# A change to a kernel

A Trainium2 kernel in Tile. Each change is traced through the code before it is run; then its result is given, and at the end why.

## The inputs

From the reference program:

~~~python
D_MODEL = 1024
BATCH = 1
SEQ = 256
DEPTH = 2
CHUNK = 64
QBLOCK = 64
N_EVEN = (DEPTH + 1) // 2
N_ODD = DEPTH // 2
A_HEADS = 8
A_HEAD_DIM = 64
A_WIDTH = A_HEADS * A_HEAD_DIM
IDX_HEADS = 16
IDX_DIM = 64
TOPK_MAX = 256
REL_BUCKETS = 32
REL_MAX_DIST = 128
B_GROUPS = 8
B_GROUP_DIM = 64
B_WIDTH = B_GROUPS * B_GROUP_DIM
B_CHUNK = 128
C_HEADS = 8
C_KEY_DIM = 128
C_VAL_DIM = 128
C_WIDTH = C_HEADS * C_VAL_DIM
D_FF = 2816
CONV_WIDTH = 3
EPS = 1e-6
AB_SPLITS = (A_WIDTH, A_WIDTH, A_WIDTH, IDX_HEADS * IDX_DIM, IDX_DIM, IDX_HEADS, B_WIDTH, B_WIDTH)
AB_IN = sum(AB_SPLITS)
C_SPLITS = (C_HEADS * C_KEY_DIM, C_HEADS * C_KEY_DIM, C_WIDTH, C_WIDTH)
C_IN = sum(C_SPLITS)
F32 = jnp.float32
DEPTH_2 = 1
DELTA_HEAD_DIM = 128
DELTA_WIDTH = D_MODEL // 2
N_DELTA_HEADS = DELTA_WIDTH // DELTA_HEAD_DIM
SHORT_CONV = 5
POOL_WINDOWS = (2, 4, 8, 16)
N_POOL_GROUPS = len(POOL_WINDOWS)
POOL_WIDTH = D_MODEL - DELTA_WIDTH
POOL_GROUP_DIM = POOL_WIDTH // N_POOL_GROUPS
def setup_inputs(seed=0):
    out = dict(first_inputs(seed))
    for name, value in second_inputs(seed + 1).items():
        if name != "x":
            out[name + "_2"] = value
    return out
def setup_inputs(seed=0):
    import zlib
    import numpy as np
    out = dict(_drawn_inputs(seed))
    spreads = {}
    factors = {'ab_b_s': 4.099,
     'norm_mix_w_2': 3.061,
     'head_norm_w_2': 6.738,
     'pool_scale_2': 3.982,
     'norm_ffn_w_2': 4.169,
     'norm_final_w_2': 2.833}
    for name, (base, spread) in spreads.items():
        noise = np.random.default_rng([zlib.crc32(name.encode()), seed]).standard_normal(out[name].shape)
        drawn = base * np.exp(spread * noise) if base else spread * noise
        out[name] = __import__('jax').numpy.asarray(drawn.astype(out[name].dtype))
    for name, factor in factors.items():
        out[name] = (out[name] * factor).astype(out[name].dtype)
    return out
~~~

## The kernel

This version passes the check below. Parts that the changes do not touch are left out, as marked.

~~~python
from contextlib import ExitStack
import numpy as np
import concourse.bass as bass
import concourse.tile as tile
from concourse import mybir
F32 = mybir.dt.float32
F32R = mybir.dt.float32r
U8 = mybir.dt.uint8
AF = mybir.ActivationFunctionType
OP = mybir.AluOpType
AX = mybir.AxisListType
PSUM = bass.MemoryType.PSUM
DRAM = bass.MemoryType.DRAM
D = 1024
S = 256
# ... lines 16 to 20 left out
NE = 16
CAP = 32
def constants():
# ... lines 24 to 47 left out
    rows = np.concatenate([np.concatenate(inv), (t % 64 != 0).astype(np.float32), np.arange(CAP) + 1.0]).astype(np.float32)[None, :]
    return {"c_base": base, "c_levels": levels, "c_onehot": onehot, "c_rows": rows}
class Kernel:
    def __init__(self, ctx, tc, I, out, dbg=None, stop=99):
        self.tc, self.nc, self.I, self.out, self.dbg, self.stop = tc, tc.nc, I, out, dbg, stop
        self.ctx = ctx
        tp = lambda **k: ctx.enter_context(tc.tile_pool(**k))
# ... lines 55 to 57 left out
        self.rawp = tp(name="raw", bufs=5)
# ... lines 59 to 65 left out
    def acc(self):
        return self.psA.tile([128, 512], F32, name="acc")
    def mm(self):
        return self.psM.tile([128, 512], F32, name="mm")
    def tp(self):
        return self.psT.tile([128, 512], F32, name="tp")
    def load(self, tile_ap, src):
        self.nc.sync.dma_start(tile_ap, src)
    def param(self, tile_ap, src):
        self.nc.gpsimd.dma_start(tile_ap, src)
    def row_bc(self, src_row, n, parts=128):
        return bass.AP(tensor=src_row.tensor, offset=src_row.offset, ap=[[0, parts], [1, n]])
    def gains(self):
        I = self.I
        rows = (I["mix_norm"][0:1, :], I["ffn_norm"][0:1, :], I["mix_norm"][1:2, :], I["ffn_norm"][1:2, :],
# ... lines 81 to 89 left out
    def plan(self):
        I, u = self.I, []
# ... lines 92 to 96 left out
        def rows(w2, c0, order=(0, 2, 4, 6)):
            for k0 in order[::2]:
                b = self.blk(w2, k0, 4, c0, 512)
                u.extend((b, k, k + 2, 0, 512) for k in (0, 2))
# ... lines 101 to 108 left out
        def ffn(l):
            wu, wd = I["ffn_w_up"][l], I["ffn_w_down"][l]
# ... lines 111 to 147 left out
        (on[0] if on else self.low).tensor_tensor(lv, v, hv.bitcast(F32), op=OP.subtract)
# ... lines 149 to 175 left out
        self.nc.vector.tensor_tensor(l, src, h.bitcast(F32), op=OP.subtract)
# ... lines 177 to 195 left out
    def formA(self, ps, x, k0, first, last, final=False):
# ... lines 197 to 219 left out
    def transposes(self, parts, ident=None, bank=None):
# ... lines 221 to 225 left out
    def rstd(self, ss, scale, n, name="rstd"):
        r = self.sm.tile([128, n], F32, name=f"{name}{n}")
        self.nc.gpsimd.tensor_scalar(r, ss, scale, EPS, op0=OP.mult, op1=OP.add)
# ... lines 229 to 239 left out
    def squares(self, t, c, hs, junk, gain=None):
        nc, gp, sm = self.nc, self.nc.gpsimd, self.rates
        two = gain is not None
# ... lines 243 to 247 left out
        nc.scalar.activation(junk, hs, AF.Square, scale=1.0 / 32, accum_out=m[0])
# ... lines 249 to 253 left out
        if two:
            hs = hg
        self.rows[t, c] = hs
        if t in self.means and t < self.ahead_rows and self.g is not None:
# ... lines 258 to 262 left out
        a = self.means.pop(t)
        def rate(x, y):
# ... lines 265 to 268 left out
        if two:
# ... lines 270 to 272 left out
            self.r[1, t] = rate(v, m[1])
            self.late_rates.append((t, a[0], m[0]))
            if t:
                for i, x, y in self.late_rates:
                    self.r[0, i] = rate(x, y)
        else:
            self.r[0, t] = rate(a[0], m[0])
    def gained(self, t):
        self.xg[t] = self.spl.tile([128, D], F32, name="xn", bufs=2)
        for q in range(2):
            cs = slice(q * 512, q * 512 + 512)
            self.nc.vector.tensor_tensor(self.xg[t][:, cs], self.rows[t, q], self.g[:, cs], op=OP.mult)
    def first_gains(self):
        nc = self.nc
        ones = self.row[:, D:D + 128]
# ... lines 288 to 293 left out
    def first_turned(self, g):
        nc = self.nc
        xn = [self.spl.tile([128, D], F32, name="xn", bufs=2) for _ in range(2)]
        half = lambda t, q: xn[t][:, q * 512:q * 512 + 512]
# ... lines 298 to 303 left out
        def turned(t, q):
            p = self.transposes([half(t, q)[:, j * 128:(j + 1) * 128] for j in range(4)], bank=self.acc() if q else None)
# ... lines 306 to 308 left out
            late.append((a, b, pv))
# ... lines 310 to 327 left out
    def keep_warm(self, n):
        p = self.tp()
        for _ in range(n):
            self.nc.tensor.matmul(p[:, :128], self.ident, self.ident, start=True, stop=True)
    def normT(self, i=0, between=()):
        nc = self.nc
        xn = [self.xg.pop(t) if t in self.xg else None for t in range(2)]
        ready = [x is not None for x in xn]
        xh, xl = self.xT()
        late = []
        def low():
            a, b, p = late.pop(0)
            self.nc.vector.tensor_tensor(b, p, a.bitcast(F32), op=OP.subtract)
        for t, q in ((0, 0), (0, 1), (1, 0), (1, 1)):
            c = slice(q * 512, q * 512 + 512)
            if xn[t] is None:
                xn[t] = self.spl.tile([128, D], F32, name="xn", bufs=2)
            half = xn[t][:, c]
            if ready[t]:
                nc.vector.tensor_scalar(half, half, self.r[i, t], None, op0=OP.mult)
            else:
                nc.vector.scalar_tensor_tensor(half, self.rows[t, q], self.r[i, t], self.g[:, c], op0=OP.mult, op1=OP.mult)
# ... lines 350 to 352 left out
            p = self.transposes([xn[t][:, (4 * q + j) * 128:(4 * q + j + 1) * 128] for j in range(4)],
# ... lines 354 to 358 left out
            late.append((a, b, pv))
        while late:
# ... lines 361 to 363 left out
    def out_steps(self, y, segs):
        ps, seen, out = {}, {}, []
        def step(c, k0, i, last):
            if c not in ps:
                ps[c] = [self.acc(), self.acc()]
            self.formA(ps[c], y[k0], i, c not in seen, last, last and len(ps) == 2 and c == segs[-1][0])
            seen[c] = True
            if last:
                for t in range(2):
                    self.add_h(t, c, ps[c][t])
        for n, (c, k0) in enumerate(segs):
            final = all(a != c for a, _ in segs[n + 1:])
            for i in (0, 2):
                out.append(lambda c=c, k0=k0, i=i, last=final and i == 2: step(c, k0, i, last))
        return out
    @staticmethod
    def halves(a, b, later):
        x = "" if len(a.shape) == 2 else " n"
        v = a.rearrange(f"p{x} (m b) -> p{x} m b", b=b)
        s = slice(b // 2, b) if later else slice(0, b // 2)
        return v[:, :, s] if len(a.shape) == 2 else v[:, :, :, s]
    @staticmethod
    def weave(main, side, rest=0):
        n, m, done = len(main), len(side), 0
        for i, f in enumerate(main):
            f()
            want = min(m, m * (i + 1) // (n - rest))
            while done < want:
                side[done]()
# ... lines 393 to 405 left out
    def along(main, side):
        for i, f in enumerate(main):
            f()
            for g, *a in side.get(i, ()):
                g(*a)
    def setup(self):
        nc, I, per = self.nc, self.I, self.per
        self.row = self.rawp.tile([128, 2048], F32, name="w")
        self.load(self.row[:32, :D], self.row_bc(I["mix_norm"][0:1, :], D, 32))
        nc.vector.memset(self.row[32:64, :D], 0.0)
        nc.gpsimd.memset(self.row[64:, :D], 0.0)
        self.h = per.tile([128, 2, D], F32, name="h")
        for t in range(2):
            for c in range(2):
                self.load(self.half(t, c), I["x"][0, t * 128:(t + 1) * 128, c * 512:(c + 1) * 512])
        self.ident = per.tile([128, 128], F32, name="ident")
        self.load(self.ident, I["c_base"][:, :128])
        self.gain_rows, self.gain_at = [None], 1
        self.means, self.r, self.rows, self.xg, self.rate_h, self.late_rates = {}, {}, {}, {}, None, []
        self.mhalf = per.tile([128, 32], F32, name="mhalf")
        nc.gpsimd.memset(self.mhalf, -0.5)
    def params(self, pool):
        nc, I, per = self.nc, self.I, self.par
        stage = pool.tile([128, 16, 128], F32, name="yb")[:44]
        rows = lambda a: a.rearrange("(a b) -> a b", b=128)
        for l in range(2):
            self.param(stage[:, 4 * l:4 * l + 3, :], I["ffn_conv_w"][l].rearrange("i (a b) -> a i b", b=128))
            self.param(stage[:, 4 * l + 3, :], rows(I["ffn_conv_b"][l]))
        self.param(stage[:12, 8:13, :], I["conv_w_2"][0].rearrange("i (a b) -> a i b", b=128))
        self.param(stage[:4, 13, :], rows(I["pool_scale_2"][0]))
        self.param(stage[:16, 14, :], I["hgrn_lb"].rearrange("l (h d) -> (l h) d", d=128))
        bc = lambda name, row, n: self.row_param(per.tile([128, n], F32, name=name), row, n)
        self.ghd = bc("ghd", I["c_out_norm"], 128)
        self.iota = self.row_param(self.per.tile([128, CAP], F32, name="iota"), I["c_rows"][:, 64 + S:], CAP)
        self.dtb = per.tile([128, 2, 4], F32, name="dtb")
        self.nea = per.tile([128, 2, 4], F32, name="nea")
        for i, n in enumerate(("fwd", "bwd")):
            self.row_param(self.dtb[:, i, :], I[f"dt_bias_{n}_2"], 4)
            self.row_param(self.nea[:, i, :], I[f"a_log_{n}_2"], 4)
# ... lines 445 to 454 stand in the diff
            nc.gpsimd.tensor_tensor(self.group, self.group, self.ident[:, 32 * i:32 * i + NE], op=OP.add)
        self.cw = [per.tile([128, 4, 44], F32, name=f"cw{l}") for l in range(2)]
        self.cw2 = per.tile([128, 5, 12], F32, name="cw2")
        self.psc = per.tile([128, 4], F32, name="psc")
        self.lb = per.tile([128, 2, 8], F32, name="lb")
# ... lines 460 to 463 left out
        def first():
            p = self.transposes([stage[:12, 8 + i, :] for i in range(4)])
            nc.vector.tensor_copy(self.cw2[:, 0:4, :], four(p)[:, :, :12])
        def second():
# ... lines 468 to 471 left out
            nc.vector.tensor_tensor(self.rw, self.rw, self.gT[:, :, None].to_broadcast([128, 8, 2 * NE]), op=OP.mult)
        return [lambda: conv(0), lambda: conv(1), first, second]
    def row_param(self, dst, row, n):
        self.param(dst, self.row_bc(row[0:1, :], n))
        return dst
    def load_rest(self):
        nc, I = self.nc, self.I
        base = self.late.tile([128, 256], F32, name="base2")
        self.load(base, I["c_base"][:, 128:])
# ... lines 481 to 483 left out
        t = self.rawp.tile([128, 2048], F32, name="w")[:, :15 * 128]
        self.load(t, I["c_levels"])
# ... lines 486 to 510 left out
    def mixer_ab(self):
        nc, I, sm = self.nc, self.I, self.sm
        with ExitStack() as st:
            sp = st.enter_context(self.tc.tile_pool(name="s1", bufs=1))
# ... lines 515 to 524 left out
            self.param(relb, I["rel_bias"])
            self.param(onehot, I["c_onehot"])
            for t in range(2):
                for c in range(2):
                    self.squares(t, c, self.half(t, c), self.acc())
            x = self.first_turned(g)
            self.param(gk, self.row_bc(I["ab_idx_k_norm"][0:1, :], 64))
            self.param(gm, self.row_bc(I["ab_gmlp_norm"][0:1, :], 512))
            self.param(ws, I["ab_w_s"][0].rearrange("g i j -> i g j"))
            self.param(bsr, I["ab_b_s"][0])
# ... lines 535 to 545 left out
            def bias_rows():
                self.load(bias, bass.AP(tensor=sc.tensor, offset=sc.offset + 127, ap=[[383, 128], [129 * 384, 8], [1, S]]))
# ... lines 548 to 579 left out
            def copied(name, dst, scale=1.0):
                def done(m, p):
                    d, e = dst[:, m - 1:m + 1, :], self.on(f"{name}{m // 2}")
                    if e is nc.scalar:
                        e.activation(d, p, AF.Copy, scale=scale)
                    else:
                        e.tensor_scalar(d, p, scale, None, op0=OP.mult)
                return done
            def pairs(n, done):
                hold = []
                def step(m):
                    if m % 2 == 0:
                        hold.append(self.mm())
                    p = hold[-1]
                    self.formB(p[:, (m % 2) * S:(m % 2 + 1) * S], x)
                    if m % 2 == 1:
                        done(m, p.rearrange("p (a c) -> p a c", a=2))
                return [lambda m=m: step(m) for m in range(n)]
            iq = [sp.tile([128, 8, S], F32R, name="b8", bufs=4) for _ in range(2)]
# ... lines 599 to 606 left out
            def scores(t, h0, per):
                W = 128 * (t + 1)
                pp = [self.tp(), self.tp()]
# ... lines 610 to 680 left out
            def turn(t, q):
# ... lines 682 to 699 left out
            gv = self.spl.tile([128, D], F32, name="xn", bufs=2).rearrange("p (t c) -> p t c", t=2)
            gu = self.spl.tile([128, D], F32, name="xn", bufs=2).rearrange("p (t c) -> p t c", t=2)
# ... lines 702 to 759 left out
    def ffn(self, l):
        nc, I, sm = self.nc, self.I, self.sm
        wu, wd = I["ffn_w_up"][l], I["ffn_w_down"][l]
        with ExitStack() as st:
# ... lines 764 to 782 left out
            def down(j, gg):
                wh, wl = [a[:, 0, :].rearrange("p (c n) -> p c n", c=2) for a in self.take(1, D, j == NJ - 1)]
                for t in range(2):
                    a = gg[0][:, t * 128:(t + 1) * 128]
                    b = gg[1][:, t * 128:(t + 1) * 128]
                    for c in range(2):
                        o = ps[c][t]
                        nc.tensor.matmul(o, a, wh[:, c, :], start=False, stop=False)
                        nc.tensor.matmul(o, a, wl[:, c, :], start=False, stop=False)
                        nc.tensor.matmul(o, b, wh[:, c, :], start=False, stop=j == NJ - 1)
# ... lines 793 to 823 left out
    def mixer_c(self):
        nc, I, sm = self.nc, self.I, self.sm
        with ExitStack() as st:
            sp = st.enter_context(self.tc.tile_pool(name="s3", bufs=1))
            wk = st.enter_context(self.tc.tile_pool(name="s3w", bufs=2))
            gco, rst = self.ghd, self.row_param(sp.tile([128, S], F32, name="rst"), I["c_rows"][:, 64:], S)
            at = sp.tile([128, 8, 2, 128], F32, name="at")
# ... lines 831 to 842 left out
            two = lambda p: p.rearrange("p (a c) -> p a c", a=2)
# ... lines 844 to 853 left out
            def pairs(done):
                hold = []
                def step(m):
                    if m % 2 == 0:
                        hold.append(self.mm())
                    p = hold[-1]
                    self.formB(p[:, (m % 2) * S:(m % 2 + 1) * S], x)
                    if m % 2 == 1:
                        done(m, p)
                return [lambda m=m: step(m) for m in range(8)]
# ... lines 864 to 883 left out
            def level(hp, li):
                b2, k2, q2 = heads(hp)
                n = 9 * hp + li
                B = 2 << li
# ... lines 888 to 901 left out
            def products(hp, a, b, mask, B=None):
# ... lines 903 to 910 left out
                src = p[:, :4 * n].rearrange("p (a c) -> p a c", a=4)
                if B:
                    src = src.rearrange("p a (m c) -> p a m c", c=B // 2)
                nc.vector.copy_predicated(part(at[:, 2 * hp:2 * hp + 2].rearrange("p h t c -> p (h t) c")),
                                          part(self.levels[:, mask:mask + 1, :].to_broadcast([128, 4, 128])), src)
            def chunk_ends(hp):
# ... lines 917 to 923 left out
                last = c64(b2)[:, :, 63:64]
# ... lines 925 to 963 left out
                ov = self.spl.tile([128, D], F32, name="xn", bufs=2)[:, :512]
# ... lines 965 to 1008 left out
    def mixer_d(self):
        nc, I, sm = self.nc, self.I, self.sm
        with ExitStack() as st:
            sp = st.enter_context(self.tc.tile_pool(name="s5", bufs=1))
            wk = st.enter_context(self.tc.tile_pool(name="s5w", bufs=2))
            self.x_stack.close()
            places = self.raw("a", 2)
            both = [p.tile([128, n], F32, name="w") for p, n in zip(places, (4096, 2048))]
            systems = [b[:, c:c + 2048].rearrange("p (n h c) -> p n h c", n=4, h=4) for b, c in ((both[0], 0), (both[0], 2048), (both[1], 0))]
            dp = self.xtp = self.x_stack.enter_context(self.tc.tile_pool(name="s5d", bufs=1, side="right"))
# ... lines 1019 to 1035 left out
            def qkv(first, dst):
# ... lines 1037 to 1041 left out
                def step(m):
                    if m == 0:
                        dst.append((sp if first == 8 else dp).tile([128, 4, S], F32, name=f"qkv{first}"))
# ... lines 1045 to 1171 left out
            def product(a, b):
                p = self.acc()
# ... lines 1174 to 1177 left out
            def level(n):
                li, g = 1 + n // 4, groups[n % 4]
                d, t = g
                part = lambda a: self.halves(a, 2 << li, d == 0)
                mask = li if d == 0 else 7 + li
                cc, uc, tb, _ = [T[g][:, i].rearrange("p (h c) -> p h c", h=4) for i in range(4)]
                h16 = lambda p: p[:, :64].rearrange("p (h c) -> p h c", h=4)
                def first():
                    W1[g] = wk.tile([128, 2, 4, 64], F32, name="W1", bufs=3)[:, 0]
                    if li < 5:
                        p = self.acc()
# ... lines 1189 to 1196 left out
                def second():
                    if li < 5:
                        p = self.acc()
                        for i in range(4):
                            nc.tensor.matmul(p[32 * i:32 * i + 32, :64], tb[:, i, :], W1[g][:, i], start=True, stop=True)
                        src = h16(p)
                        b = 2 << li
                        both = lambda a: part(a).rearrange("p h (k m) c -> p h k m c", k=4)
                        nc.vector.copy_predicated(both(U[g]), both(lvl(mask)), src.rearrange("p h (m c) -> p h m c", c=b // 2)[
                            :, :, None].to_broadcast([128, 4, 4, 32 // b, b // 2]))
                        if li < 4:
                            nc.vector.copy_predicated(part(uc), part(lvl32(mask)), src.rearrange("p h (m c) -> p h m c", c=b // 2))
                        return
                    p = product(T[g], W1[g])
                    src = p[:, :256].rearrange("p (h m c) -> p h m c", h=4, c=1 << li)
                    nc.vector.copy_predicated(part(U[g]), part(lvl(mask)), src)
# ... lines 1213 to 1226 left out
                return first, second, third
            sc = sm.tile([128, 8], F32, name="sc8", bufs=1)
            def queries(i):
                if i == 0:
                    qs = self.spl.tile([128, D], F32, name="xn", bufs=2).rearrange("p (a b) -> p a b", a=4)
                    nc.scalar.activation(qs, qT[0], AF.Square)
                    qT.append(qs)
                elif i > 1:
# ... lines 1235 to 1237 left out
                    p = self.acc()
# ... lines 1239 to 1243 left out
                else:
                    p = self.tp()
# ... lines 1246 to 1255 left out
            def pool_load(gi):
                p = self.mm()
                self.formB(p[:, :S], x)
                buf = self.spl.tile([128, D], F32, name="xn", bufs=2)
# ... lines 1260 to 1263 left out
            def pool_sum(gi):
                buf = pool[gi]
                cur, first, step, i = buf[:, :280], 0, 1, 1
                while step < 2 << gi:
                    nxt = buf[:, i * 280:(i + 1) * 280]
                    first += step
                    self.on(f"sum{gi}").tensor_tensor(nxt[:, first:], cur[:, first:], cur[:, first - step:280 - step], op=OP.add)
                    cur, step, i = nxt, step * 2, 3 - i
                pool[gi] = buf[:, 16:272], cur[:, 15 + (1 << gi):]
            def pool_mean(gi):
# ... lines 1274 to 1276 left out
                for e, c0 in enumerate((0, S - 8)):
                    pe = pm[:, c0:c0 + 8]
                    nc.gpsimd.tensor_tensor(pe, cur[:, c0:c0 + 8], inv[:, gi, e, :], op=OP.mult)
                    nc.gpsimd.tensor_tensor(pe, pe, up[:, c0:c0 + 8], op=OP.subtract)
                pool[gi] = pm
            def pool_out(gi):
                pp = self.acc()[:, :S]
                nc.tensor.matmul(pp, pw[:, gi, :], pool[gi], start=True, stop=True)
                nc.scalar.activation(yP[0][:, gi, :], pp, AF.Copy, scale=psc[:, gi:gi + 1])
# ... lines 1286 to 1294 left out
            def start(d):
                g, o = (d, d), (d, 1 - d)
                p = into(self.tp(), U[g], vb[g])
# ... lines 1298 to 1301 left out
                if self.on(f"w{d}") is nc.scalar:
                    nc.scalar.activation(wT[d], p, AF.Copy, scale=-1.0)
                else:
                    nc.vector.tensor_scalar(wT[d], p, -1.0, None, op0=OP.mult)
            def state(d):
                p = into(self.tp() if d else self.mm(), kd[d, d], vn[d, d])
                st1[d] = t4(wk, "st1")
                self.copy(f"state{d}", st1[d], p)
            def fresh(d):
                o = (d, 1 - d)
                p = self.tp() if d else self.mm()
# ... lines 1313 to 1318 left out
            def outputs(t):
# ... lines 1320 to 1328 left out
                for h in range(4):
                    nc.scalar.activation(four(ov[t])[:, h, :], four(p)[:, h, :], AF.Square, scale=sc[:, 4 * t + h:4 * t + h + 1],
# ... lines 1331 to 1339 left out
            def outputs_turned(t):
                if t == 0:
                    y.extend(self.spl.tile([128, D], F32R, name="xn", bufs=2).rearrange("p (k c) -> p k c", k=4) for _ in range(2))
# ... lines 1343 to 1346 left out
            def z_done(ps):
                gz.append(sp.tile([128, 2, 512], F32, name="qkv8"))
                for t in range(2):
                    nc.scalar.activation(gz[0][:, t, :], ps[t], AF.Tanh, scale=0.5)
                    nc.vector.scalar_tensor_tensor(gz[0][:, t, :], gz[0][:, t, :], 1.0, ps[t], op0=OP.add, op1=OP.mult)
            vs, qs, ks = qkv(8, vT), qkv(0, qT), qkv(4, kT)
            levels = [level(n) for n in range(24)]
            out = self.out_steps({0: y, 4: yP}, ((0, 4), (1, 4), (0, 0), (1, 0)))
            def experts():
                self.x_stack.close()
                for b, *_ in self.units:
# ... lines 1358 to 1374 stand in the diff
                             ("h", [a for _, _, a in levels])):
                steps.update((f"{name}{i}", f) for i, f in enumerate(fs))
            for name, f, n in (("rates", rates, 5), ("keys", keys, 5), ("decays", decays, 4), ("exps", exps, 4),
                               ("late", late_decays, 4), ("products", products, 2), ("matrix", matrix, 4), ("turned", turned, 4),
                               ("load", pool_load, 4), ("sum", pool_sum, 4), ("mean", pool_mean, 4), ("pout", pool_out, 4),
# ... lines 1380 to 1383 left out
            assert sorted(self.ORDER_D.split()) == sorted(steps)
            for name in self.ORDER_D.split():
                steps[name]()
        self.rate_h = None
        self.dump("h6", self.h.rearrange("p a b -> p (a b)"))
# ... lines 1389 to 1463 stand in the diff
                                     stop=k0 == 4)
            halves = [(t, q, slice(q * 512, q * 512 + 512)) for t in range(2) for q in range(2)]
            for t, q, c in halves:
                p = self.transposes([chunk(self.rows[t, q], j) for j in range(4)], bank=self.acc())
                (nc.scalar.copy if t else nc.vector.tensor_copy)(xnT[:, 4 * q:4 * q + 4, t * 128:(t + 1) * 128],
                                                                 p.rearrange("p (j c) -> p j c", j=4))
            router(0)
            router(4)
            parts = wk.tile([128, 512], F32, name="yv")
            nc.vector.tensor_copy(parts[:, :S], logits[:, :S])
            p = self.mm()
            lt = p[:, :2 * NE].rearrange("p (t e) -> p t e", t=2)
            for t in range(2):
                nc.tensor.matmul(lt[:, t, :], parts[:, t * 128:(t + 1) * 128], self.group, start=True, stop=True)
            nmx, den = [wk.tile([128, 2], F32, name=n) for n in ("nmx", "den")]
            nc.vector.tensor_reduce(nmx, lt, axis=AX.X, op=OP.max, negate=True)
            rate = [self.r[0, t] for t in range(2)]
            for t in range(2):
# ... lines 1482 to 1489 stand in the diff
            both = wk.tile([128, 2, S], F32, name="yv")
            wkt, cnt = both[:NE, 0], both[:NE, 1]
            self.keep_warm(16)
            left = p[:NE, :S]
            for _ in range(CAP // 8):
                m8 = wk.tile([NE, 8], F32, name="m8e")
# ... lines 1496 to 1500 left out
            nc.vector.tensor_tensor(cnt, cnt, wkt, op=OP.mult)
            p = self.transposes([cnt[:, :128], cnt[:, 128:]])
            slot = p.rearrange("p (t c) -> p t c", t=4)
            def chosen(e0, e1):
                for t in range(2):
# ... lines 1506 to 1532 stand in the diff
                for t in range(2):
                    nc.vector.tensor_scalar(rp[:, t], oh[:, t, e:e + 1, :].to_broadcast([128, 4, CAP]), pr[:, t, e:e + 1],
                                            None, op0=OP.mult)
                p = self.transposes([rp[:, t].rearrange("p r c -> p (r c)") for t in range(2)])
                sct = wk.tile([128, 2, 128], F32, name="sct")
                nc.scalar.copy(sct, p[:, :S].rearrange("p (t c) -> p t c", t=2))
                return sct
            ones = wk.tile([1, 128], F32, name="ones1")
            nc.gpsimd.memset(ones, 1.0)
            acc = []
            hidden = self.gain[0].tile([128, D], F32, name="gain").rearrange("p (a c) -> p a c", a=2)
# ... lines 1544 to 1550 stand in the diff
                    for c in (0, 512):
                        p = self.tp()
                        nc.tensor.matmul(p, ones, self.gfin[:1, D + c:D + c + 512], start=True, stop=True)
                        nc.scalar.copy(self.gfin[:, c:c + 512], p)
# ... lines 1555 to 1569 stand in the diff
                        nc.vector.tensor_tensor(hg, hg, p, op=OP.mult)
                p = self.transposes([hg.rearrange("p (q j) -> p j q", j=4)[:, j, :] for j in range(4)])
                nc.scalar.copy(hT, p.rearrange("p (j c) -> p j c", j=4))
                py = [self.mm(), self.tp()]
                def down(v, j, cb, row, c0, c1, start, stop):
                    h = hT[:, j, cb * 32:(cb + 1) * 32]
                    nc.tensor.matmul(columns(py, c0, c1)[32 * row:32 * row + 32], h, v, start=start, stop=stop)
                def back(c0, c1):
                    yv = wk.tile([128, 512], F32, name="yv")[:, :c1 - c0]
                    (nc.scalar.copy if c0 else nc.vector.tensor_copy)(yv, columns(py, c0, c1))
                    first, last = e in (0, NE - 1) if c0 else e == 0, e >= NE - 2 if c0 else e == NE - 1
# ... lines 1581 to 1596 stand in the diff
                        back(c, c + 512)
                    if e == NE - 2:
                        for t in range(2):
# ... lines 1600 to 1612 stand in the diff
                h, p, s = self.h[:, t, cs], columns(acc[t], c0, c1), ss[t]
                nc.vector.tensor_tensor(h, h, p, op=OP.add)
                nc.scalar.activation(p, h, AF.Square, scale=1.0 / 32, accum_out=s[n])
                if n == 1:
                    gp.tensor_scalar(s[0], s[0], s[1], EPS, op0=OP.add, op1=OP.add)
                if n < 2:
                    nc.vector.tensor_tensor(fin(t)[:, cs], h, self.gfin[:, cs], op=OP.mult)
# ... lines 1620 to 1622 left out
            def store(t):
                f, rate = fin(t), ss[t][2]
                (_, a), (_, b), (_, c) = self.LAST
                nc.vector.tensor_scalar(f[:, :a], f[:, :a], rate, None, op0=OP.mult)
                nc.scalar.activation(f[:, a:b], f[:, a:b], AF.Copy, scale=rate)
                nc.vector.scalar_tensor_tensor(f[:, b:], self.h[:, t, b:], rate, self.gfin[:, b:D], op0=OP.mult, op1=OP.mult)
                for c0, c1 in ((0, a), (a, D)):
                    self.load(self.out[0, t * 128:(t + 1) * 128, c0:c1], f[:, c0:c1])
            for e in range(NE):
# ... lines 1632 to 1634 left out
    ON_POOL = (
# ... lines 1636 to 1638 left out
        "cx4 cy10 cy11 cy13 cy20 cy21 cy23 cy28 cy29 iq1 iq2 iq3 iq4 iq6 iq7 k0 k3 kd1 kd3 kn0 kn1 late0 "
# ... lines 1640 to 1665 left out
    ORDER_D = (
        "rates0 k0 k1 rates1 k2 rates2 k3 rates3 load0 k4 sum0 load1 rates4 sum1 keys0 mean0 keys1 load2 "
# ... lines 1668 to 1676 left out
    LAST = (0, 512), (512, 768), (768, 1024)
# ... lines 1678 to 1684 left out
    def run(self):
        self.order, self.engines = self.ctx.enter_context(ExitStack()), None
        self.in_order("SP", "Activation", "Pool", "DVE")
        self.ahead, self.ahead_rows = 3, 2
# ... lines 1689 to 1691 left out
        with ExitStack() as st:
            self.gain.append(st.enter_context(self.tc.tile_pool(name="gain2", bufs=1)))
            self.spl = st.enter_context(self.tc.tile_pool(name="spl", bufs=4))
# ... lines 1695 to 1697 left out
            self.xtp = self.x_stack.enter_context(self.tc.tile_pool(name="xtp", bufs=1, side="right"))
# ... lines 1699 to 1720 left out
_NAMES = (
# ... lines 1722 to 1724 left out
    "dt_bias_bwd_2", "head_norm_w_2", "pool_w_2", "pool_scale_2", "w_out_2", "norm_ffn_w_2", "router_w_2",
    "expert_w_gate_2", "expert_w_up_2", "expert_w_down_2", "norm_final_w_2",
)
def kernel(**inputs):
# ... lines 1729 to 1734 left out
    for n, a in named.items():
        arrays[f"in_{n}_dram"] = a
        aps[n] = nc.dram_tensor(f"in_{n}_dram", a.shape, mybir.dt.from_np(a.dtype), kind="ExternalInput").ap()
    out = nc.dram_tensor("out_0_dram", (1, S, D), F32, kind="ExternalOutput").ap()
# ... lines 1739 to 1743 left out
~~~

## The check

Each version is built for the chip and then run in the instruction-level simulator with its race detector on. The run must end, and the outputs must be finite and agree with the reference within bounds. A version can fail by a data race, a semaphore race, a deadlock, NaN or inf, wrong values, a read of memory that it has not written, or a refusal by the build. The simulator fills memory that was never written with NaN and refuses most reads of bytes that still belong to an earlier tile. Tile gives a tile its slot at its first write; tiles of one tag take their slots in the order in which the code first writes them, while other ready work may be reordered; a deadlock over slots is found when the kernel is built.

## Change 1, to the kernel above

~~~diff
--- before.py
+++ after.py
@@ -445,10 +445,10 @@
         self.rw = self.per.tile([128, 8, 2 * NE], F32, name="rw")
         nc.gpsimd.memset(self.rw, 0.0)
         self.gT = self.per.tile([128, 8], F32, name="gT")
-        for u in range(2):
-            self.param(self.rw.rearrange("p (a u) e -> p a u e", u=2)[:, :, u, :NE],
-                       I["router_w_2"][0].rearrange("(a p u) e -> p a u e", a=4, u=2)[:, :, u, :])
-        self.param(self.gT.rearrange("p (a u) -> p a u", u=2), I["norm_ffn_w_2"][0].rearrange("(a p u) -> p a u", a=4, u=2))
+        for u in range(4):
+            self.param(self.rw.rearrange("p (a u) e -> p a u e", u=4)[:, :, u, :NE],
+                       I["router_w_2"][0].rearrange("(a p u) e -> p a u e", a=2, u=4)[:, :, u, :])
+        self.param(self.gT.rearrange("p (a u) -> p a u", u=4), I["norm_ffn_w_2"][0].rearrange("(a p u) -> p a u", a=2, u=4))
         self.group = self.per.tile([128, NE], F32, name="group")
         nc.gpsimd.tensor_copy(self.group, self.ident[:, :NE])
         for i in range(1, 4):
@@ -1358,17 +1358,18 @@
                     if "v" not in b:
                         self.fetch(b)
                 self.expert_plan()
-                a, b = self.raw("b", 2)
-                more_places([(b, 2), (a, 2), (self.rawp, 1), (self.rawp, 1)])
+                a, = self.raw("b", 1)
+                more_places([(a, 4), (self.rawp, 1), (self.rawp, 1)])
             def more_experts():
                 st.close()
                 self.late_stack.close()
                 self.side = self.ctx.enter_context(self.tc.tile_pool(name="side", bufs=1, side="right", reuse_waits="tile"))
-                a, b, c = self.raw("c", 3)
-                more_places([(a, 2), (b, 2), (c, 2), (self.rawp, 1), (self.rawp, 1)])
+                a, b = self.raw("c", 2)
+                self.late_places = [(self.rawp, 1), (self.rawp, 1)]
+                more_places([(a, 2), (b, 4)])
             def more_places(slots):
-                self.slots += slots
-                self.expert_ahead(sum(n for _, n in self.slots))
+                self.new += [(p, n, -1) for p, n in slots]
+                self.expert_ahead()
             steps = {"experts": experts, "solved": lambda: more_places([(places[0], 2), (self.rawp, 1), (places[1], 1)]), "more": more_experts}
             for name, fs in (("k", ks), ("v", vs), ("q", qs), ("z", self.formA_steps(x, z_done)), ("o", out),
                              ("f", [a for a, _, _ in levels]), ("s", [a for _, a, _ in levels]),
@@ -1389,75 +1390,79 @@
     def expert_plan(self):
         wg, wu, wd = [self.I[f"expert_w_{n}_2"][0] for n in ("gate", "up", "down")]
         src = []
-        def pairs(v):
-            src.extend((v[n, :, i * 2048:(i + 1) * 2048], None if i else v[n]) for n in range(4) for i in range(2))
+        def rows(v):
+            for b in range(2):
+                for i in range(4):
+                    src.append({n: v[b, :, i * 2048:(i + n) * 2048] for n in (1, 2, 4) if i % n == 0})
         for e in range(NE):
             for w in (wg, wu):
-                pairs(w[e].rearrange("(a p u) c -> a p (u c)", a=4, u=2))
+                rows(w[e].rearrange("(a p u) c -> a p (u c)", a=2, u=4))
             if e < NE - 1:
-                pairs(wd[e].rearrange("(cb q j) c -> cb q (j c)", cb=4, j=4))
+                rows(wd[e].rearrange("(b q j) c -> b q (j c)", b=2, j=8))
             else:
-                v = wd[e].rearrange("(cb q j) c -> j q cb c", cb=4, j=4)
-                src += [(v[j, :, :, c0:c1], None) for c0, c1 in self.LAST for j in range(4)]
-        self.src, self.slots, self.blocks, self.used, self.placed, self.free = src, [], [], 0, 0, []
+                v = wd[e].rearrange("(b q h j) c -> j q b h c", b=2, h=2, j=4)
+                src += [{1: v[j, :, :, :, c0:c1]} for c0, c1 in self.LAST for j in range(4)]
+        self.src, self.blocks, self.used, self.new, self.filled, self.free, self.gfin = src, [], 0, [], [], [], None
     def raw(self, name, n, bufs=1):
         return [self.ctx.enter_context(self.tc.tile_pool(name=f"raw{name}{i}", bufs=bufs, side="right", reuse_waits="tile"))
                 for i in range(n)]
-    def slot(self):
-        i, n = self.placed, len(self.slots)
-        return self.slots[i] if i < n else self.turn[(i - n) % n]
-    def place(self):
-        if not self.free:
-            pool, n = self.slot()
-            self.placed += 1
-            t = pool.tile([128, 2048 * n], F32, name="w")
-            self.free = [t[:, i * 2048:(i + 1) * 2048] for i in range(n)]
-        return self.free.pop(0)
-    def expert_ahead(self, n):
-        while (i := len(self.blocks)) < min(n, len(self.src)):
-            src, two = self.src[i]
-            if i == len(self.src) - 12 and self.gfin is None:
-                self.gfin = self.place()
-                self.load(self.gfin[:1, D:], self.I["norm_final_w_2"].rearrange("(a b) -> a b", a=1))
-            if not self.free and self.slot()[1] == 2:
-                if i + 2 > n:
+    def place(self, sizes):
+        places = self.new or self.filled
+        for i, (pool, n, last) in enumerate(places):
+            if n in sizes:
+                if last >= self.used:
+                    return None
+                del places[i]
+                self.filled.append((pool, n, len(self.blocks) + n - 1))
+                return pool.tile([128, 2048 * n], F32, name="w"), n
+        return None
+    def expert_ahead(self):
+        while (i := len(self.blocks)) < len(self.src):
+            src, small = self.src[i], i >= len(self.src) - 12
+            if not self.free:
+                p = self.place((1, 2, 4) if small else src)
+                if p is None:
                     return
-                if two is not None:
-                    t = self.slot()[0].tile([128, 4096], F32, name="w")
-                    self.placed += 1
-                    self.load(t, two)
-                    self.blocks += [t[:, :2048], t[:, 2048:]]
+                t, n = p
+                parts = [t[:, i * 2048:(i + 1) * 2048] for i in range(n)]
+                if not small:
+                    self.load(t, src[n])
+                    self.blocks += parts
                     continue
-            v = self.place()
-            if len(src.shape) == 3:
-                v = v[:, :src.shape[1] * src.shape[2]].rearrange("p (a c) -> p a c", a=src.shape[1])
-            self.load(v, src)
-            self.blocks.append(v)
+                self.free = parts
+            v, a = self.free.pop(0), src[1]
+            if small and self.gfin is None:
+                self.gfin, a = v, None
+                self.load(v[:1, D:], self.I["norm_final_w_2"].rearrange("(a b) -> a b", a=1))
+            else:
+                if small:
+                    v = v[:, :4 * a.shape[3]].rearrange("p (b h c) -> p b h c", b=2, h=2)
+                self.load(v, a)
+                self.blocks.append(v)
     def expert_block(self, use):
         use(self.blocks[self.used])
         self.used += 1
-        self.expert_ahead(self.used + self.room)
+        self.expert_ahead()
     def moe(self):
         nc, I = self.nc, self.I
-        slots, ahead, block = self.slots, self.expert_ahead, self.expert_block
+        block = self.expert_block
         with ExitStack() as st:
             place = lambda name, n: st.enter_context(self.tc.tile_pool(name=name, bufs=n, reuse_waits="tile"))
-            kept = place("kept", 1)
             sp = st.enter_context(self.tc.tile_pool(name="s6", bufs=1))
             wk = st.enter_context(self.tc.tile_pool(name="s6w", bufs=1))
             pr = sp.tile([128, 2, NE], F32, name="pr")
             oh = sp.tile([128, 2, NE, CAP], F32, name="oh")
-            xg = [sp.tile([128, 8, 128], F32, name="xg")]
-            last, rest = place("last", 1), place("rest", 1)
-            slots.append((last, 2))
-            self.turn, self.room, self.gfin = slots, sum(n for _, n in slots), None
-            xnT = rest.tile([128, 3072], F32, name="w")[:, :2048].rearrange("p (k c) -> p k c", k=8)
-            xn = kept.tile([128, 2048], F32, name="w").rearrange("p (t c) -> p t c", t=2)
-            ahead(self.room)
+            rows_of = lambda: sp.tile([128, 8, 128], F32, name="xg", bufs=2)
+            xg = []
+            last = place("last", 1)
+            xnT = last.tile([128, 8192], F32, name="w")[:, :2048].rearrange("p (k c) -> p k c", k=8)
+            self.new += [(last, 4, -1)] + [(p, n, -1) for p, n in self.late_places]
+            self.expert_ahead()
+            assert not self.new
             rw, iot = self.rw, self.iota[:, None, :]
             logits = self.mm()
             def chunk(v, k):
-                return v.rearrange("p (a c u) -> p a u c", c=128, u=2)[:, k // 2, k % 2, :]
+                return v.rearrange("p (a c u) -> p a u c", c=128, u=4)[:, k // 4, k % 4, :]
             def router(k0):
                 for k in range(k0, k0 + 4):
                     nc.tensor.matmul(logits[32 * (k - k0):32 * (k - k0) + 32, :S], rw[:, k, :], xnT[:, k, :], start=k0 == 0,
@@ -1482,8 +1487,6 @@
                 nc.vector.tensor_tensor(nmx[:, t:t + 1], nmx[:, t:t + 1], rate[t], op=OP.mult)
                 nc.scalar.activation(pr[:, t, :], lt[:, t, :], AF.Exp, scale=rate[t], bias=nmx[:, t:t + 1],
                                      accum_out=den[:, t:t + 1])
-            for t, q, c in halves:
-                nc.scalar.activation(xn[:, t, c], self.rows[t, q], AF.Copy, scale=rate[t])
             nc.vector.reciprocal(den, den)
             nc.vector.tensor_tensor(pr, pr, den[:, :, None].to_broadcast([128, 2, NE]), op=OP.mult)
             p = self.transposes([pr[:, 0, :], pr[:, 1, :]])
@@ -1506,27 +1509,22 @@
                     n = e1 - e0
                     nc.vector.tensor_tensor(oh[:, t, e0:e1], iot.to_broadcast([128, n, CAP]),
                                             slot[:, t, e0:e1, None].to_broadcast([128, n, CAP]), op=OP.is_equal)
-            def gather(k, e0, e1, p):
+            def rated(g):
+                ohr = self.side.tile([128, 2, 4, CAP], F32, name="rp").rearrange("p t r c -> p t (r c)")
                 for t in range(2):
-                    nc.tensor.matmul(p, chunk(xn[:, t], k), oh[:, t, e0:e1].rearrange("p e c -> p (e c)"),
-                                     start=t == 0, stop=t == 1)
-            def gather_first(k0):
-                p = self.acc()
-                for i in range(2):
+                    nc.vector.tensor_scalar(ohr[:, t], oh[:, t, 4 * g:4 * g + 4].rearrange("p e c -> p (e c)"), rate[t], None,
+                                            op0=OP.mult)
+                xg.append(rows_of())
+                return ohr
+            def gather(g, ohr, k0, n, p):
+                for i in range(n):
                     q, k = p[:, i * 128:(i + 1) * 128], k0 + i
-                    gather(k, 0, 4, q)
-                    nc.scalar.activation(xg[0][:, k, :], q, AF.Copy, scale=self.gT[:, k:k + 1])
-            def gather_rest():
-                xg.append(rest.tile([128, 3072], F32, name="w").rearrange("p (k c) -> p k c", k=8))
-                for k in range(8):
-                    p = self.acc()
-                    gather(k, 4, NE, p[:, :384])
-                    if k % 2:
-                        nc.vector.tensor_scalar(xg[1][:, k, :], p[:, :384], self.gT[:, k:k + 1], None, op0=OP.mult)
-                    else:
-                        nc.scalar.activation(xg[1][:, k, :], p[:, :384], AF.Copy, scale=self.gT[:, k:k + 1])
+                    for t in range(2):
+                        nc.tensor.matmul(q, chunk(self.h[:, t, :], k), ohr[:, t], start=t == 0, stop=t == 1)
+                    nc.scalar.activation(xg[g][:, k, :], q, AF.Copy, scale=self.gT[:, k:k + 1])
             chosen(0, 4)
-            gather_first(0)
+            first = rated(0)
+            gather(0, first, 0, 2, self.acc())
             chosen(4, NE)
             def scatter_rows(e):
                 rp = self.side.tile([128, 2, 4, CAP], F32, name="rp")
@@ -1544,7 +1542,7 @@
             def columns(banks, c0, c1):
                 return banks[c0 // 512][:, c0 % 512:c0 % 512 + c1 - c0]
             def expert(e):
-                x = lambda k: xg[e > 3][:, k, (e % 4 if e < 4 else e - 4) * CAP:][:, :CAP]
+                x = lambda k: xg[e // 4][:, k, (e % 4) * CAP:][:, :CAP]
                 pg = []
                 hg, hT = hidden[:, 0], hidden[:, 1].rearrange("p (j c) -> p j c", j=4)
                 if e == NE - 1:
@@ -1555,15 +1553,19 @@
                 for i in range(2):
                     p = self.mm()
                     def project(v, k):
+                        w = v.rearrange("p (b q h j) -> p b h q j", b=2, h=2, j=4)
                         for cb in range(4):
-                            nc.tensor.matmul(p[32 * cb:32 * cb + 32, :], x(k), v[:, cb * 512:(cb + 1) * 512], start=k == 0,
-                                             stop=k == 7)
+                            nc.tensor.matmul(p[32 * cb:32 * cb + 32, :], x(k), w[:, cb // 2, cb % 2], start=k == 0, stop=k == 7)
                     for k in range(8):
                         block(lambda v: project(v, k))
                         if e == 0 and i == 0 and k % 2 == 0 and k < 6:
-                            gather_first(k + 2)
+                            gather(0, first, k + 2, 2, self.acc())
                     if i == 0:
                         sct = scatter_rows(e)
+                        if e % 4 == 3 and e < NE - 1:
+                            ohr = rated(e // 4 + 1)
+                            for k in (0, 4):
+                                gather(e // 4 + 1, ohr, k, 4, self.tp())
                     if i == 0:
                         nc.scalar.activation(hg, p, AF.Silu)
                     else:
@@ -1581,16 +1583,14 @@
                     for t in range(2):
                         nc.tensor.matmul(columns(acc[t], c0, c1), sct[:, t, :], yv, start=first, stop=last)
                 if e < NE - 1:
-                    for cb in range(4):
-                        for i in range(2):
-                            def use(v):
-                                for b, c in enumerate((0, 512)):
-                                    for u in range(2):
-                                        down(v[:, u * D + c:u * D + c + 512], 2 * i + u, cb, 2 * ((b + i) % 2) + u, c, c + 512,
-                                             cb == 0, cb == 3)
-                                if self.used + 1 == self.room:
-                                    gather_rest()
-                            block(use)
+                    for n in range(8):
+                        def use(v):
+                            for b, c in enumerate((0, 512)):
+                                for u in range(2):
+                                    j = 2 * (n % 4) + u
+                                    down(v[:, u * D + c:u * D + c + 512], j % 4, 2 * (n // 4) + j // 4, 2 * ((b + n) % 2) + u, c,
+                                         c + 512, n < 2, n > 5)
+                        block(use)
                     if e == 0:
                         acc.extend([self.acc(), self.acc()] for _ in range(2))
                     for c in (0, 512):
@@ -1600,13 +1600,15 @@
                             nc.vector.tensor_tensor(self.half(t, 1), self.half(t, 1), acc[t][1], op=OP.add)
                             acc[t][1] = self.acc()
                 else:
+                    ends.extend(rows_of() for _ in range(2))
                     for n, (c0, c1) in enumerate(self.LAST):
                         for j in range(4):
-                            block(lambda v: [down(v[:, i, :], j, i, i, c0, c1, j == 0, j == 3) for i in range(4)])
+                            block(lambda v: [down(v[:, i // 2, i % 2, :], j, i, i, c0, c1, j == 0, j == 3) for i in range(4)])
                         back(c0, c1)
                         for t in range(2):
                             finish(t, n, c0, c1)
-            fin = lambda t: xg[1].rearrange("p k c -> p (k c)")[:, t * D:(t + 1) * D]
+            ends = []
+            fin = lambda t: ends[t].rearrange("p k c -> p (k c)")
             ss = [[wk.tile([128, 1], F32, name=f"ss{t}{n}") for n in range(3)] for t in range(2)]
             def finish(t, n, c0, c1):
                 gp, cs = nc.gpsimd, slice(c0, c1)
~~~

### Trace

1. The hunks in order.
- `params`: `rw` and `gT` are loaded with `a=2, u=4`.
- `experts`/`more_experts`: places become (rawb0, 4), (rawc0, 2), (rawc1, 4); two `rawp` places move to `late_places`; places enter `self.new`.
- `expert_plan`/`place`/`expert_ahead`: blocks are offered in runs of 1, 2 or 4; down weights use `b=2, j=8`; lists `new`, `filled`.
- `moe` head: pools `kept` and `rest` go; tag `xg` gets `bufs=2`; `xnT` moves into pool `last` (tag `w`, [128, 8192]), which is also a place; `chunk` uses `u=4`.
- The ScalarE copies into `xn` are removed.
- `rated` (tag `rp`, pool `side`) and `gather` from `self.h` are new.
- `x` indexes `xg[e // 4]`.
- `project` reads a strided view; gathers at e = 3, 7, 11 use `self.tp()`.
- The down loop runs over `n` in 0..7.
- `ends` takes two `xg` tiles for `fin`.

2. Do the feature orders agree? `rw[:, k]`, `gT[:, k]`, `chunk(v, k)` and the gate/up rows all map k = 4a + u, partition p to feature 512a + 4p + u. For the 512-wide `self.rows[t, q]`, `chunk` has a = 1 and j = u, stored at `xnT[:, 4q + j]`. Block `i` of `v[b]` in `rows` is u = i, so k = 4b + i. All five match.

3. Hidden order. `w[:, cb // 2, cb % 2]` selects hidden column 1024b + 8q + 4h + j with cb = 2b + h, 512 columns per matmul. After the transposes, `hT[:, j, cb*32...]` holds that unit on partition q. Down block n = 4b + i holds rows 1024b + 8q + 2i + u. For n = 0, u = 1: `j = 1`, `hT` index 1, cb 0. For n = 3, u = 0: `j = 6`, index 2, cb 1, unit 8q + 6. For n = 7, u = 1: `j = 7`, index 3, cb 3, unit 1024 + 8q + 7. The last expert's `(b q h j)` view with `v[:, i // 2, i % 2, :]` gives cb = i. No mismatch appears.

4. Start flags of the down loop. At n = 0 bank 0 gets quadrants 0, 1 and bank 1 gets 2, 3; n = 1 swaps them. Each bank and quadrant is first written at n < 2 and last at n > 5. The Trainium skill, page "PSUM — Partial Sum Buffer", states that a first matmul clears the bits of one bank only on the quadrants it writes, so these groups leave each other alone. In `gather`, each 128-column group runs t = 0 and t = 1 before the next start, which closes that case as well.

5. SBUF space per partition. Old: rawb 16 + 16, rawc 48, `kept` 8, `last` 16, `rest` 12, `xg` 4, total 120 KiB. New: rawb 32, rawc 16 + 32, `last` 32, `xg` 2 × 4, total 120 KiB. The `rawp` places still number 5 against `bufs=5`. Nothing grows.

6. Placement by hand, with `used = 0`. `experts`: rawb0 takes blocks 0–3, `rawp` takes 4 and 5. At i = 6 the sizes are {1, 2}; the first match in `filled` has `last = 4 >= 0`, so `place` returns None. `ORDER_D` is partly left out, so both orders are run. `solved` then `more`: 6–7, 8, 9, then 10–11, 12–15. `more` then `solved`: 6–7, 8–11, then 12–13, 14, 15. Either way `moe` starts at i = 16. There `src[16]` has keys {1, 2, 4}, the first entry of `self.new` is `(last, 4, -1)`, and `-1 >= 0` is false. So `pool.tile([128, 8192], F32, name="w")` is taken from `last` and `self.load(t, src[4])` is traced at once. Blocks 20 and 21 go to `rawp`, and `assert not self.new` holds.

7. Who gets the one slot of `last`? The pool is `place("last", 1)`, one buffer, and both tiles carry tag `w`. The order in the code:
- `xnT = last.tile([128, 8192], F32, name="w")...` only names the tile.
- `self.expert_ahead()` writes the weight tile for blocks 16–19 by DMA.
- Later, `(nc.scalar.copy if t else nc.vector.tensor_copy)(xnT[:, 4 * q:4 * q + 4, ...])` is the first write of `xnT`.

Tile gives the slot at the first write and keeps the code's order of first writes within a tag. The weight tile therefore holds the slot, and the copies into `xnT` wait for its release.

8. When is the weight tile released? Each of the first 15 experts has 8 gate, 8 up and 8 down blocks, so blocks 16–19 are down blocks n = 0..3 of expert 0. Their readers are `down(...)`, which read `hT`. `hT` comes from `hg`, which comes from `project` reading `xg[0]`. `xg[0]` comes from `gather` with `first = rated(0)`, which reads `oh`. `oh` comes from `slot`, `cnt`, `pr`, `lt`, `logits`, and `logits` comes from `router` reading `xnT[:, k, :]`. The chain is closed: `xnT` waits for the slot, the slot waits for expert 0's down matmuls, and those wait for `xnT`. Before the change `xnT` lived in `rest`, whose second tile was first written in `gather_rest` after the router. No printed line now moves the load behind the writes of `xnT`. The finding is a cycle over the slot of `last`, independent of timing.

9. Tag `rp`, one buffer. `first` is last read by the gather at e = 0, k = 4 (chunks 6, 7), before `scatter_rows(0)` writes the next `rp`. At e = 3 the scatter tile is read by its transposes before `rated(1)` writes. The order of writes and reads alternates cleanly.

10. Tag `xg`, two buffers. Group 1 is written at e = 3. Group 2 at e = 7 takes group 0's slot, last read by expert 3. Group 3 at e = 11 takes group 1's slot, last read by expert 7. `ends[0]` and `ends[1]` are first written in `finish`, after expert 15's projections. `finish` writes columns 0–768 and `store` writes 768–1024 before the DMA reads them, so `fin` is fully covered.

11. `gather` reads `self.h`, which inside `moe` is first changed at e = 14, after the last gather at e = 11. The rate now scales the one-hot rows per token partition, the same product as before if `self.rows[t, q]` equals the halves of `self.h`. Some of the lines that set this are left out. The removed copies ordered nothing but `xn`, which is gone.

12. The rest of the stream. There are 15 × 24 + 16 + 12 = 388 blocks, small from i = 376. When `used` reaches `len(self.blocks)` every place has `last < used`, and size 1 is always offered, so `self.blocks[self.used]` exists. `gfin` takes the first of 13 small parts; at least 18 parts of other places precede its place in `filled`, so it is not reused.

13. Weighing. Layouts, flags, space and the `rp` and `xg` tags close. The slot cycle of steps 7 and 8 is certain on every schedule. A deadlock over slots is found when the kernel is built, ahead of any value question such as the one left open in step 11. The forecast is a deadlock on the single slot of pool `last`.

Verdict before the run: it deadlocks (chance of passing: 9 in 100).

### Result

The version deadlocked.

~~~text
DeadlockException: Deadlock detected!
Tile w_9163 (needed by I-9188, InstTensorCopy from kernel.py::1473) is waiting for a slot of tag 'w' (without tag= or offset=, a tile's tag is its name) of pool 'last' (bufs=1); all of that tag's slots are held by w_9164.
Tile w_9315 (needed by I-9316, InstDMACopy from kernel.py::73) is waiting for a slot of tag 'w' (without tag= or offset=, a tile's tag is its name) of pool 'raw' (bufs=5); all of that tag's slots are held by w_8876, w_8878, w_9021, w_9166, w_9168.
If the tiles on a line above must be live at the same time, raise bufs= for their tag or give some of them another tag.
  line 1741, in kernel: with tile.TileContext(nc) as tc:
~~~

## Trying a fix

Steps 7 and 8 found this: `w_9163` is `xnT`, first written by the copy at line 1473, and `w_9164`, holding the one slot of `last`, is the weight tile of blocks 16–19. The `raw` line follows from it. The load must be traced after the router's reads.

~~~diff
--- before.py
+++ after.py
@@ -1458,6 +1458,4 @@
             xnT = last.tile([128, 8192], F32, name="w")[:, :2048].rearrange("p (k c) -> p k c", k=8)
             self.new += [(last, 4, -1)] + [(p, n, -1) for p, n in self.late_places]
-            self.expert_ahead()
-            assert not self.new
             rw, iot = self.rw, self.iota[:, None, :]
             logits = self.mm()
@@ -1475,4 +1473,6 @@
             router(0)
             router(4)
+            self.expert_ahead()
+            assert not self.new
             parts = wk.tile([128, 512], F32, name="yv")
             nc.vector.tensor_copy(parts[:, :S], logits[:, :S])
~~~

`xnT` now makes the first write in `last`, and the weight DMA waits only for the two `router` calls, which need no expert weight. The list `new` is untouched, so blocks 16–21 land as before and the assert holds; space stays at 120 KiB. No printed line in between calls `block`. The remaining risk is a fault that the deadlock hid, above all the equality of `self.rows` and `self.h` left open in step 11, or a left-out line. Chance of passing: 84 in 100.

The patched version was refused by the build.

~~~text
ValueError: Unable to balance aps with more than 3 dims for APs w_11611 and in_expert_w_down_2_dram with shapes [128, 4, 1, 512] and [128, 2, 2, 512]; aps [[8192, 128], [512, 4], [1, 1], [1, 512]] and [[8192, 128], [1048576, 2], [4096, 2], [1, 512]]
  Generated at kernel.py:73
  line 1741, in kernel: with tile.TileContext(nc) as tc:
~~~

### A second try, on top of the first

The deadlock is gone, and a build refusal that it hid now shows. The source is the last expert's down view `(b q h j) c -> j q b h c`, loaded by `self.load(v, a)`. In `in_expert_w_down_2_dram`, q steps 8 × 1024 = 8192, b steps 1024 × 1024 = 1048576 and h steps 4 × 1024 = 4096. As 1048576 is not 2 × 4096, b and h cannot merge, so with the 512 columns four dims remain. On the `w_11611` side they merge to [512, 4]. The old `cb` had one step and needed three dims; the change to `b=2, h=2` set this off. A repair has to load each b alone, which keeps the hidden order that `project` and `hT` share. All three `LAST` ranges pass this line; the other weight loads have contiguous rows.

~~~diff
--- before.py
+++ after.py
@@ -1438,5 +1438,6 @@
                 if small:
                     v = v[:, :4 * a.shape[3]].rearrange("p (b h c) -> p b h c", b=2, h=2)
-                self.load(v, a)
+                for b in range(2):
+                    self.load(v[:, b], a[:, b])
                 self.blocks.append(v)
     def expert_block(self, use):
~~~

Each DMA now has shape [128, 2, 512] or [128, 2, 256], three dims on both sides, and the two write disjoint halves of one part. Only small blocks reach this branch, because `self.free` is filled only for them, so `v` always has its b dim. The 12 loads become 24, with places and space unchanged. The error came at the `TileContext` exit, after tracing, so what remains is mainly a race or wrong values, with step 11 still resting on left-out lines. Chance of passing: 86 in 100.

The patched version passed the check.

The run confirms both patches together; the second was not tested alone, and the version was not run on a chip. They cure both faults and keep the change. Given up: the loads of blocks 16–21 are traced behind the router, though 20 and 21 lie in `rawp`. "must be traced after the router's reads" is too strict: the stated rule asks only that `xnT` be written first, so just behind the loop over `halves` is another place; that place was not run. "A repair has to load each b alone" is too strict as well: one load for each h also leaves three dims on both sides. The two loads of a block write halves of a part only for the 512-column range; for the 256-column ranges each writes a quarter.

## Why change 1 failed

The check's stated rule decides the deadlock: within a tag a slot goes to the tile first written in code order. Before the change `ahead(self.room)` also stood ahead of the copies, but `xnT` lived in `rest`, which was no place for weights.

The deadlock hid a second fault, whose rule the build's message gives: the two sides of a DMA must balance in at most three dims. Neighbouring dims with more than one element each, such as b and h here, merge only where the outer step equals the inner step times the inner count.

On a chip. The build stops while the instructions are being ordered, so no program exists and nothing reaches a chip.

The trace in hindsight. Steps 7 and 8 decided the forecast, and the first run's message confirms that slot wait. Step 6 rested on the partly left-out `ORDER_D` and ran both orders; both give i = 16. Step 11 rested on left-out lines for `self.rows`; the patched version keeps that `gather` and passed, which settles the doubt for this check. The trace did not foresee the second fault: step 3 checked which hidden unit each element of the last expert's view holds, not how many dims its DMA needs, so "Layouts" in step 13 closes for the order of the elements only. Nor did it foresee the second wait, in pool `raw`. Step 12's "every place has `last < used`" misses the place that holds `gfin`: its `last` counts one block more than it holds. That place stands behind the others in `filled`, so the step's conclusion is not changed.

To carry over. When a change adds a tile to a tag, find the order in which the tag's tiles are first written in the code, not the order of the `tile()` calls. Where a tile must wait for a slot, follow the last readers of the tiles that hold the slots back, and check that the slot can be freed without the waiting tile. When a change alters the dims of a DMA's view, also multiply out the steps and count the dims that are left after merging.
